# Input projection, attention and convolution mixing, output projection, residual and norm

A Trainium2 kernel in Tile, and a series of changes to it. Each change is traced through the code, then its result is given.

The kernel streams weight pieces through `load`, `split` and matmuls: `split` turns each float32 piece into a high and a low float32r half, and three matmuls per product add them up in PSUM. Eight input groups use either plain products or a seven-product scheme with `P1`, `P5`, `P7` and `P6`, and four output groups follow with the mixed rows in `mixh` and `mixl`. Attention, convolution and normalisation of each group run as tasks that `later` and `run_tasks` place between the pieces, with generators that yield a number of real pieces (all but "x", "m" and "k"). Tiles share few slots by tag, such as `cq`, `cb0`, `cb1`, `u2` and the eight PSUM banks, so code order decides whether a slot is free in time. From `top[0] + 1` to `n - 8` the loop stands inside `tc.manual_schedule()`, and Tile's dependencies place the waits.

## The inputs

The reference program's inputs, by name, type and shape:

~~~text
x: float32 [1, 256, 4096]
meta_tokens: float32 [16, 4096]
norm_g: float32 [1, 4096]
w_in: float32 [1, 4096, 16384]
conv_w: float32 [1, 3, 2048]
attn_norm_g: float32 [1, 2048]
conv_norm_g: float32 [1, 2048]
w_out: float32 [1, 4096, 4096]
final_norm_g: float32 [4096]
~~~

## The kernel

This version passes the check below. Parts that the changes do not touch are left out, as marked.

~~~python
import math
from contextlib import ExitStack
import concourse.bass as bass
import concourse.tile as tile
from concourse import mybir
from concourse._compat import with_exitstack
F32 = mybir.dt.float32
F32R = mybir.dt.float32r
I32 = mybir.dt.int32
AF = mybir.ActivationFunctionType
ALU = mybir.AluOpType
AX = mybir.AxisListType
P = 128
D = 4096
KC = D // P
SEQ = 256
META = 16
L = SEQ + META
XROW = 320
HEADS = 16
UNITS = 32
UNITS_PER = 16
GROUPS = 8
EPS = 1e-6
ZW = 416
NEG = -1.0e30
SEED = float(0x5F1FFFF9)
NA = 2.38924456
NB = 0.703952253
RS = -0.375 * NB
WARM = 10
LOADS, SPLITS, RING = 8, 5, 6
HELD = (1, 4, 7, 10, 13)
LENT = (2, 5, 8, 11, 14, 15, 6, 3, 9)
SJ = (2, 1, 5, 4, 8, 11, 7, 14, 15, 10, 6, 13, 3, 9)
OUT_ORDERS = (
    (0, 1, 2, 3, 4, 5, 6, 7, 8, 9, 12, 14, 10, 15, 11, 13),
    (0, 1, 2, 3, 8, 4, 9, 5, 10, 6, 11, 7, 12, 14, 13, 15),
    (0, 1, 8, 2, 9, 3, 10, 4, 11, 5, 12, 6, 13, 7, 14, 15),
    (0, 1, 8, 2, 9, 3, 10, 4, 11, 5, 12, 6, 13, 7, 14, 15),
)
OUT_SJ = (8, 9, 10, 11, 12, 13)
MIXED = {(0, "A"): 1, (1, "B"): 2, (3, "A"): 3, (6, "B"): 4, (7, "B"): 6, (10, "A"): 5}
def hwid(g):
    return 384 if g == GROUPS + 3 else 512
def sevens(g):
    return OUT_SJ[1:3] if g == GROUPS else OUT_SJ if g > GROUPS else SJ if g else ()
def seven(g, j):
    return j in sevens(g)
def in_pieces():
    out, zone = [], []
    def pair(g, j):
        for q in "ABTU" if seven(g, j) else "AB":
            out.append((q, g, j))
    def block(u, b, kcs):
        for kc in kcs:
            out.append(("p", (u, b), kc))
    def blocks_of(g, pairs):
        return [(2 * g + u, b, kcs) for u, b in pairs for kcs in ((0, 1), (2, 3))]
    first = ((0, 0), (0, 1), (0, 2), (0, 3), (1, 0), (1, 1), (1, 2))
    last = ((1, 3),)
    for g in range(GROUPS):
        plain = [j for j in range(KC // 2) if not seven(g, j)]
        left = blocks_of(g - 1, last) if g else []
        for n, j in enumerate(plain):
            if left:
                block(*left.pop(0))
            pair(g, j)
            if g == 0 and 4 <= j < 13:
                out.append(("x", j - 4))
        zone += [("R", g)] * (len(out) - len(zone))
        todo = blocks_of(g, first)
        for j in sevens(g):
            pair(g, j)
            block(*todo.pop(0))
        for t in todo:
            block(*t)
        zone += [("S", g)] * (len(out) - len(zone))
    for i, t in enumerate(blocks_of(GROUPS - 1, last)):
        block(*t)
        if i:
            out.append(("m", 0))
    zone += [("Z", GROUPS - 1)] * (len(out) - len(zone))
    return out, zone
G0, CW0, AG0, CG0, NPAR = 0, 32, 80, 96, 112
@with_exitstack
def kernel_body(ctx, tc, xt, xin, xm, par, fg, w1, w2, out):
    nc = tc.nc
    const = ctx.enter_context(tc.tile_pool(name="const", bufs=1))
    wk = ctx.enter_context(tc.tile_pool(name="wk", bufs=1))
    wp = ctx.enter_context(tc.tile_pool(name="wp", bufs=4))
    wp.tile([P, 56], F32, name="pad_w", bufs=1)
    wk.tile([P, 32], F32, name="pad_wk")
    pp = ctx.enter_context(tc.tile_pool(name="pp", bufs=1, space=bass.MemoryType.PSUM))
    dp = ctx.enter_context(tc.tile_pool(name="dp", bufs=1, space=bass.MemoryType.DRAM))
# ... lines 96 to 98 left out
    def bank(nm, i=None):
        if i is None:
            i = free[0][turn[0] % len(free[0])]
            turn[0] += 1
        return pp.tile([P, 512], F32, tag=f"b{i}", name=nm)
    ones = wk.tile([P, P], F32, tag="zl0", name="ones")
# ... lines 105 to 108 left out
    pt = const.tile([P, NPAR], F32, name="pt")
    nc.sync.dma_start(out=pt, in_=par)
    pieces, zone = in_pieces()
    ends, fin, top = {}, {}, {}
    for i, p in enumerate(pieces):
        if p[0] == "p":
            ends[p[1]] = i
        elif p[0] in "ABTU":
            top[p[1]] = i
        if p[0] == "p" and zone[i][0] == "S":
            fin[p[1][0] // 2] = i
    n1 = len(pieces)
    for g in range(GROUPS, GROUPS + 4):
        for at_, j in enumerate(OUT_ORDERS[g - GROUPS]):
            for q in "ABTU" if seven(g, j) else "AB":
                pieces.append((q, g, j))
                if g == GROUPS and (at_, q) in MIXED:
                    pieces.append(("m", MIXED[at_, q]))
                if g == GROUPS + 1 and (at_, q) == (4, "A"):
                    pieces.append(("k", 6))
        fin[g] = len(pieces) - 1
    for kc in range(8):
        pieces.append(("o", 8, kc))
    n = len(pieces)
    real = [i for i, p in enumerate(pieces) if p[0] in "ABTUpo"]
    nth = {i: sum(k < i for k in real) for i in range(n)}
    where, c1, c2 = {}, 0, 0
    for i, p in enumerate(pieces):
        if p[0] in "pAB" and i < n1:
            where[i] = w1[c1]
            c1 += 1
        elif p[0] in "ABo":
            where[i] = w2[c2]
            c2 += 1
    sumd = {j: dp.tile([P, 2, 4, P], F32, name=f"sumd{j}") for j in LENT}
    mixd = [dp.tile([P, 4, SEQ], F32, name=f"mixd{g}") for g in range(GROUPS - 1)]
    ident = const.tile([P, P], F32, name="ident")
# ... lines 146 to 148 left out
    eight = const.tile([P, META], F32, name="eight")
# ... lines 150 to 154 left out
    at = const.tile([P, 4 * P], F32, name="at")
    nc.vector.memset(at[:, :P], 0.0)
    a3 = const.tile([META, P], F32, name="a3")
    nc.vector.memset(a3, 0.0)
    zmask = const.tile([P, L], F32, name="zmask")
# ... lines 160 to 162 left out
    one = const.tile([P, 1], F32, name="one")
    nc.vector.memset(one, 1.0)
    half = const.tile([P, 1], F32, name="half")
    nc.vector.memset(half, 0.5)
    rstd = const.tile([P, L], F32, name="rstd")
    rt = const.tile([P, 2], F32, name="rt")
    rq = const.tile([P, 2], F32, name="rq")
    rt2 = const.tile([P, 2], F32, name="rt2")
    fac = const.tile([P, 8], F32, name="fac")
    sq9 = const.tile([P, 9], F32, name="sq9")
    def rsqrt_raw(src, n, eps, x, y, t):
        v = nc.vector
        v.tensor_scalar(out=x, in0=src, scalar1=eps, scalar2=None, op0=ALU.add)
# ... lines 176 to 185 left out
    def small(nm):
        return [wk.tile([P, 8], F32, tag=f"sm{i}", name=f"{nm}{i}") for i in range(3)]
    xctx = ExitStack()
    xp = xctx.enter_context(tc.tile_pool(name="xp", bufs=1, side="right"))
    xs = [xp.tile([P, 4, 2, XROW], F32R, name=f"xs{j}") for j in range(8)]
    xp.tile([P, 40], F32, name="pad_x")
    sctx = ExitStack()
    sp = sctx.enter_context(tc.tile_pool(name="sp", bufs=1))
    S = {j: sp.tile([P, 2, 4, P], F32R, name=f"sum{j}") for j in HELD}
    xr = {}
    def load_x(j, parts=1):
        t = wk.tile([P, 2, L], F32, tag="cb0" if j % 2 else "cq", name=f"xr{j}")
        for i in range(parts):
            c = slice(2 * i // parts, 2 * (i + 1) // parts)
            nc.sync.dma_start(out=t[:, c, :], in_=xt[:, 2 * j + c.start:2 * j + c.stop, :])
        xr[j] = t
    def prep_x(j, parts=1):
        t = xr.pop(j)
        x = xs[j // 2][:, 2 * (j % 2):2 * (j % 2) + 2, :, :L]
        for i in range(2):
# ... lines 206 to 210 left out
            if parts == 2:
                nc.scalar.copy(out=x[:, i, 0, :], in_=t[:, i, :])
                nc.vector.tensor_tensor(out=x[:, i, 1, :], in0=t[:, i, :], in1=x[:, i, 0, :].bitcast(F32), op=ALU.subtract)
        if parts == 1:
            nc.scalar.copy(out=x[:, :, 0, :], in_=t)
            nc.vector.tensor_tensor(out=x[:, :, 1, :], in0=t, in1=x[:, :, 0, :].bitcast(F32), op=ALU.subtract)
        if j in HELD:
            token_sums(S[j], t[:, :, META:], j)
    def lent(j):
        return sp.tile([P, 2, 4, P], F32R, tag="lent", name=f"lent{j}", bufs=2)
    def late_sums(j):
        x = xs[j // 2][:, 2 * (j % 2):2 * (j % 2) + 2, :, META:L].bitcast(F32)
        t = wk.tile([P, 2, SEQ], F32, tag="cb1", name=f"xt{j}")
        nc.vector.tensor_tensor(out=t, in0=x[:, :, 0], in1=x[:, :, 1], op=ALU.add)
        d = lent(j)
        f = raw_sums(t, j)
        yield 3
        nc.scalar.copy(out=d[:, 0], in_=f)
        yield 1
        nc.vector.tensor_tensor(out=d[:, 1], in0=f, in1=d[:, 0].bitcast(F32), op=ALU.subtract)
        yield 1
        nc.sync.dma_start(out=sumd[j], in_=d.bitcast(F32))
    def kept_sums(d, t, j):
        f = raw_sums(t, f"o{j}", V)
        yield 1
        nc.scalar.copy(out=d[:, 0], in_=f)
        yield 1
        nc.vector.tensor_tensor(out=d[:, 1], in0=f, in1=d[:, 0].bitcast(F32), op=ALU.subtract)
    def raw_sums(t, j, v=nc.gpsimd):
        a11, a21 = t[:, 0, :P], t[:, 0, P:]
        a12, a22 = t[:, 1, :P], t[:, 1, P:]
        f = wk.tile([P, 4, P], F32, tag="u2", name=f"sf{j}", bufs=2)
        v.tensor_tensor(out=f[:, 0, :], in0=a21, in1=a22, op=ALU.subtract)
        v.tensor_tensor(out=f[:, 2, :], in0=a11, in1=a21, op=ALU.subtract)
        v.tensor_tensor(out=f[:, 1, :], in0=f[:, 0, :], in1=a11, op=ALU.subtract)
        v.tensor_tensor(out=f[:, 3, :], in0=a12, in1=f[:, 1, :], op=ALU.add)
        return f
    def token_sums(dst, t, j):
        f = raw_sums(t, j)
        nc.scalar.copy(out=dst[:, 0], in_=f)
        nc.vector.tensor_tensor(out=dst[:, 1], in0=f, in1=dst[:, 0].bitcast(F32), op=ALU.subtract)
    mixh, mixl = [], []
    def open_mix(g0):
        if g0 == 0:
            sctx.close()
        mixp = ctx.enter_context(tc.tile_pool(name=f"mixp{g0}", bufs=1))
        mixh.extend(mixp.tile([P, 4, SEQ], F32R, name=f"mixh{g}") for g in range(g0, g0 + 4))
        mixl.extend(mixp.tile([P, 4, SEQ], F32R, name=f"mixl{g}") for g in range(g0, g0 + 4))
    raws, splits, S2 = {}, {}, {}
    def load(i):
        p = pieces[i]
        if p[0] in "TU":
            return
        if p[:2] == ("A", 0) and p[2] > 0:
            load_x(p[2])
        if p[0] == "A" and 0 < p[1] < GROUPS and p[2] in LENT and seven(*p[1:]):
            S[p[2]] = lent(p[2])
            nc.sync.dma_start(out=S[p[2]].bitcast(F32), in_=sumd[p[2]])
        t = wp.tile([P, 1024], F32, tag="raw", name=f"raw{i}", bufs=5)
        raws[i] = t
        if p[0] == "x":
            if p[1] < 8:
                r, c = divmod(p[1], 4)
                nc.sync.dma_start(out=t, in_=xin[r * P:(r + 1) * P, c * 1024:(c + 1) * 1024])
            else:
                nc.sync.dma_start(out=t[:, :512], in_=xm)
        elif p[0] in "mk":
            nc.sync.dma_start(out=t.rearrange("p (a b) -> p a b", a=4), in_=mixd[p[1]])
        elif i < 2:
            for h in range(2):
                nc.sync.dma_start(out=t[:, 512 * h:512 * h + 512], in_=where[i][:, 512 * h:512 * h + 512])
                if i == 0 and h == 0:
                    nc.sync.dma_start(out=xr[0][:, 1:, :], in_=xt[:, 1:2, :])
        else:
# ... lines 285 to 287 left out
    def split(i):
        p = pieces[i]
        if p[:2] == ("A", 0):
            prep_x(p[2], 2 if p[2] == 0 else 1)
# ... lines 292 to 294 left out
            w = 1024 if p[1] < 8 else 512
            nc.scalar.activation(out=t[:, :w], in_=t[:, :w], func=AF.Square, accum_out=sq9[:, p[1]:p[1] + 1])
            return
        if p[0] in "mk":
            t = raws.pop(i).rearrange("p (a b) -> p a b", a=4)
            if p[0] == "k":
                for q in range(2):
                    S2[12 + q] = wk.tile([P, 2, 4, P], F32R, tag="cb0" if q else "cq", name=f"osum{12 + q}")
                    later(now[0], kept_sums, S2[12 + q], t[:, 2 * q:2 * q + 2], 12 + q)
                return
            h, lo = mixh[p[1]], mixl[p[1]]
            nc.scalar.copy(out=h, in_=t)
            for q in range(2):
                j = 2 * p[1] + q
                if j in OUT_SJ and j < 12:
                    S2[j] = fgs["pool"].tile([P, 2, 4, P], F32R, tag=f"keep{j - 8}", name=f"osum{j}")
                    later(now[0], kept_sums, S2[j], t[:, 2 * q:2 * q + 2], j)
            return lambda: nc.vector.tensor_tensor(out=lo, in0=t, in1=h.bitcast(F32), op=ALU.subtract)
        t = sums.pop(p) if p[0] in "TU" else raws.pop(i)
        two = p[0] in "AB" and seven(p[1], p[2])
        hw = hwid(p[1]) if p[0] in "ABTU" else 512
        w = hw if two and p[0] == "B" else 2 * hw
        if n - 8 <= i < n - RING:
            h, lo = (fgs["pool"].tile([P, 1024], F32R, tag=f"keep{2 * (i - n + 8) + q}", name=f"keep{i}_{q}")
                     for q in range(2))
        else:
            h = wp.tile([P, 1024], F32R, tag="wh", name=f"wh{i}", bufs=RING)
            lo = wp.tile([P, 1024], F32R, tag="wl", name=f"wl{i}", bufs=RING)
        splits[i] = (h, lo)
        def low(c):
            nc.vector.tensor_tensor(out=lo[:, c], in0=t[:, c], in1=h[:, c].bitcast(F32), op=ALU.subtract)
# ... lines 326 to 334 left out
        elif two:
            s = wp.tile([P, 1024], F32, tag="tt", name=f"t{i}", bufs=1)
            sums[("T",) + p[1:]], sums[("U",) + p[1:]] = s, t
        def rest():
            if not two or p[0] == "A":
                low(slice(0, w))
                return
            a = sums.pop(("A",) + p[1:])
            c1, c2 = slice(0, hw), slice(hw, 2 * hw)
            nc.vector.tensor_tensor(out=s[:, :2 * hw].rearrange("p (a b) -> p a b", a=2),
                                    in0=a[:, :2 * hw].rearrange("p (a b) -> p a b", a=2),
                                    in1=t[:, c2].unsqueeze(1).broadcast_to([P, 2, hw]), op=ALU.add)
            nc.vector.tensor_tensor(out=t[:, c2], in0=a[:, c2], in1=s[:, c1], op=ALU.add)
            low(c1)
            nc.vector.tensor_tensor(out=t[:, c1], in0=t[:, c1], in1=t[:, c2], op=ALU.add)
        return rest
    psum = {}
    def mm_k(ps, b, k, h, lo):
        x = xs[k // 4][:, k % 4, :, :L]
        s = 0 if b < 2 else META - 2
        o = ps[:, s:L]
        nc.tensor.matmul(out=o, lhsT=h, rhs=x[:, 0, s:], start=k == 0, stop=False)
        nc.tensor.matmul(out=o, lhsT=h, rhs=x[:, 1, s:], start=False, stop=False)
        nc.tensor.matmul(out=o, lhsT=lo, rhs=x[:, 0, s:], start=False, stop=k == KC - 1)
    def mm_p(key, j, a, h, lo):
        o = psum[key][:, :hwid(key[0])]
        last = left[key] == 1
        nc.tensor.matmul(out=o, lhsT=a[1], rhs=h, start=key not in begun, stop=False)
        begun.add(key)
        nc.tensor.matmul(out=o, lhsT=a[0], rhs=h, start=False, stop=False)
        nc.tensor.matmul(out=o, lhsT=a[0], rhs=lo, start=False, stop=last)
        left[key] -= 1
    begun, left = set(), {}
    D11, D12, D21, D22, P1, P5, P7, P6 = range(8)
    USES = {"A": (P1, D12), "B": (D11,), "T": (P5, P7), "U": (D21, P6)}
    def works(i):
        _, g, j = pieces[i]
        lo_, hi_ = slice(0, hwid(g)), slice(hwid(g), 2 * hwid(g))
        def a(t, kk):
            k = 2 * j + kk
            if g >= GROUPS:
                return [m[k // 4][:, k % 4, t * P:(t + 1) * P] for m in (mixh, mixl)]
            return [xs[k // 4][:, k % 4, q, META + t * P:META + (t + 1) * P] for q in range(2)]
        if not seven(g, j):
            return {"A": ((D11, a(0, 0), lo_), (D21, a(1, 0), lo_), (D12, a(0, 1), hi_), (D22, a(1, 1), hi_)),
                    "B": ((D11, a(0, 1), lo_), (D21, a(1, 1), lo_), (D12, a(0, 0), hi_), (D22, a(1, 0), hi_))}
        def s(q):
            t = (S2 if g >= GROUPS else S)[j]
            return [t[:, 0, q - 1], t[:, 1, q - 1]]
        return {"A": ((P1, a(0, 0), lo_), (D12, s(4), hi_)), "B": ((D11, a(0, 1), lo_),),
                "T": ((P5, s(1), lo_), (P7, s(3), hi_)), "U": ((D21, a(1, 1), lo_), (P6, s(2), hi_))}
    for q, g, j in (p for p in pieces if p[0] in "ABTU"):
        for o in USES[q] if seven(g, j) else (D11, D21, D12, D22):
            left[g, o] = left.get((g, o), 0) + 1
    def mm_in(i):
        p = pieces[i]
        if p[0] in "xmk":
            return
        wh, wl = splits.pop(i)
        if p[0] == "p":
            _, (u, b), kc = p
            if kc == 0:
                psum[u, b, "p"] = bank(f"mm{u}_{b}", block_bank(i))
            for kk in range(8):
                c = slice(kk * P, (kk + 1) * P)
                mm_k(psum[u, b, "p"], b, kc * 8 + kk, wh[:, c], wl[:, c])
            return
        for q, st, c in works(i)[p[0]]:
            key = p[1], q
            if key not in begun:
                psum[key] = bank(f"P{q}_{p[1]}", (q + 4 * p[1]) % 8)
            mm_p(key, p[2], st, wh[:, c], wl[:, c])
    def block_bank(i):
        kind, g = zone[i]
        (u, b), d = pieces[i][1], 4 * (g % 2)
        if kind == "R":
            return 4 - d
        if kind == "Z":
            return d
        return d + D22 if g else (4, 5, 6, 0, 1, 2, 4)[4 * u + b]
    def spare(i):
        kind, g = zone[i] if i < n1 else ("Z", GROUPS - 1)
        d = 4 * (g % 2)
        if kind == "R":
            return [(4 - d + q) % 8 for q in (3, 1, 2)] if g else [7]
        if kind == "Z":
            return [d + 3, d + 1, d + 2]
        return [d + D22] if g else [7]
    tasks, now = [], [0]
    def later(at, fn, *args):
        tasks.append((at, fn, args))
    def run_tasks(i):
        while True:
            ready = [t for t in tasks if t[0] <= i]
            if not ready:
                return
            t = min(ready, key=lambda t: t[0])
            tasks.remove(t)
            g = t[2] if t[1] is None else t[1](*t[2])
            if g is not None:
                k = next(g, None)
                if k is not None:
                    tasks.append((after(i, k), None, g))
    V, A, G, T = nc.vector, nc.scalar, nc.gpsimd, nc.tensor
    def finish_stats():
        sst = wk.tile([P, 8], F32, tag="sm3", name="sst")
# ... lines 441 to 443 left out
        rep = wk.tile([P, 3, P], F32, tag="u2", name="rep", bufs=2)
        for i in range(3):
            V.tensor_scalar(out=rep[:, i, :], in0=ones, scalar1=sst[:, i:i + 1], scalar2=None, op0=ALU.mult)
        ss = bank("ss_x")
        T.matmul(out=ss[:, :META], lhsT=rep[:, 2, :], rhs=eight, start=True, stop=True)
        T.matmul(out=ss[:, META:META + P], lhsT=rep[:, 0, :], rhs=ident, start=True, stop=True)
        T.matmul(out=ss[:, META + P:L], lhsT=rep[:, 1, :], rhs=ident, start=True, stop=True)
        m = wk.tile([P, L], F32, tag="zm", name="xmean")
        V.tensor_scalar(out=m, in0=ss[:, :L], scalar1=1.0 / 32.0, scalar2=None, op0=ALU.mult)
        x, y, t = (wk.tile([P, L], F32, tag=q, name=f"st{q}", bufs=2 if q == "u2" else 1) for q in ("u2", "zl0", "kT1"))
# ... lines 454 to 460 left out
        for q in range(4):
            V.tensor_scalar(out=fac[:, 2 * q:2 * q + 2], in0=rt if q < 2 else rt2, scalar1=RS, scalar2=None,
                            op0=ALU.mult)
    def blocks(dst, src, n, i, engines):
        d = dst.rearrange("p (c x) -> p c x", c=n)
        s = src.rearrange("p (c x) -> p c x", c=n)
        for j in range(4):
            e = engines[(i + j) % len(engines)]
            e(out=d[32 * j:32 * j + 32, :, 32 * i:32 * i + 32], in_=s[32 * i:32 * i + 32, :, 32 * j:32 * j + 32])
    cy = {}
    def k_block(u, src):
        kt = wk.tile([P, L], F32, tag=f"kT{u % 2}", name=f"kT{u}")
        V.tensor_tensor(out=kt, in0=src, in1=rstd, op=ALU.mult)
        hd[u, "k"] = kt
    def v_block(u, src, at_):
        vt = wk.tile([P, L + META], F32, tag="vt", name=f"vt{u}")
        G.memset(vt[:, L:L + META], 0.0)
        V.tensor_tensor(out=vt[:, :L], in0=src, in1=rstd, op=ALU.mult)
        def vtrans():
            y = wk.tile([P, 416], F32, tag="zs", name=f"yv{u}")
            V.transpose(out=y[:, :L + META], in_=vt[:, :L + META])
            yield 1
            vv = wk.tile([P, 2 * P], F32, tag=f"vv{u % 2}", name=f"vv{u}")
            for i in range(4):
                blocks(vv, y[:, :2 * P], 2, i, (A.copy,))
                yield 1
            v3 = wk.tile([META, P], F32, tag=f"v3{u % 2}", name=f"v3{u}")
            for i in range(4):
                A.copy(out=v3[:, 32 * i:32 * i + 32], in_=y[32 * i:32 * i + META, 2 * P:2 * P + 32])
            hd[u, "v"] = (vv, v3)
        later(at_, vtrans)
    def c_block(u, src):
        c = wk.tile([P, SEQ + 2], F32, tag="cc", name=f"cc{u}")
        V.tensor_tensor(out=c, in0=src, in1=rstd[:, META - 2:], op=ALU.mult)
        hd[u, "c"] = c
    def h_block(u, src, at_):
        c = hd.pop((u, "c"))
        V.tensor_tensor(out=c, in0=src, in1=c, op=ALU.mult)
        def conv():
            V.tensor_tensor(out=c, in0=c, in1=rstd[:, META - 2:], op=ALU.mult)
            yield 1
            y = wk.tile([P, SEQ], F32, tag=f"cy{u % 2}", name=f"cy{u}")
            w = [pt[:, CW0 + 3 * u + i:CW0 + 3 * u + i + 1] for i in range(3)]
            A.mul(out=y, in_=c[:, 0:SEQ], mul=w[0])
            yield 1
            V.scalar_tensor_tensor(out=y, in0=c[:, 1:SEQ + 1], scalar=w[1], in1=y, op0=ALU.mult, op1=ALU.add)
            V.scalar_tensor_tensor(out=y, in0=c[:, 2:SEQ + 2], scalar=w[2], in1=y, op0=ALU.mult, op1=ALU.add)
            cy[u] = y
        later(at_, conv)
    def plain_block(u, b, e):
        ps = psum.pop((u, b, "p"))
        if b == 0:
            k_block(u, ps[:, :L])
        elif b == 1:
            v_block(u, ps[:, :L], after(e, 1))
        elif b == 2:
            c_block(u, ps[:, META - 2:L])
        else:
            h_block(u, ps[:, META - 2:L], after(e, 1 if u % 2 else 8))
    gr = {}
    def open_rows(g):
        cb = wk.tile([P, 2, 512], F32, tag=f"cb{g % 2}", name=f"cb{g}")
        gr[g] = dict(cb=cb)
        if g:
            A.copy(out=cb[:, 1], in_=psum.pop((g, D22)))
    def evict(g):
        s = gr[g]
        cq = s["cq"] = wk.tile([P, 2, 512], F32, tag="cq", name=f"cq{g}")
        cb = s["cb"]
        if g:
            p1, p5, p7, p6 = (psum.pop((g, q)) for q in (P1, P5, P7, P6))
            A.copy(out=cq[:, 0], in_=p1)
            V.tensor_tensor(out=cb[:, 0], in0=p6, in1=cq[:, 0], op=ALU.add)
            V.tensor_tensor(out=cq[:, 1], in0=p7, in1=cb[:, 0], op=ALU.add)
            V.tensor_tensor(out=cb[:, 1], in0=p5, in1=cb[:, 1], op=ALU.add)
            V.tensor_tensor(out=cb[:, 0], in0=p5, in1=cb[:, 0], op=ALU.subtract)
# ... lines 537 to 547 left out
    def silu(g, q):
        z = gr[g][q][1]
        s = wk.tile([P, 2, 2, P], F32, tag="u2", name=f"sg{q}{g}", bufs=2)
        for t in range(2):
            A.activation(out=s[:, t], in_=z[:, t], func=AF.Sigmoid, scale=rt[:, t:t + 1])
            G.tensor_tensor(out=z[:, t], in0=z[:, t], in1=s[:, t], op=ALU.mult)
    def conv_out(g):
        bb, z = gr[g]["c"]
        for t in range(2):
            G.tensor_tensor(out=z[:, t], in0=z[:, t], in1=bb[:, t], op=ALU.mult)
            for u in range(2):
                y = cy[2 * g + u].rearrange("p (t x) -> p t x", t=2)
                G.tensor_tensor(out=z[:, t, u], in0=z[:, t, u], in1=y[:, t], op=ALU.mult)
    def squares(g, q):
        y = gr[g][q][1]
        if "ss" not in gr[g]:
            gr[g]["ss"] = wk.tile([P, 8], F32, tag="sm3", name=f"ss{g}")
        ss = gr[g]["ss"]
        j = wk.tile([P, P], F32, tag="junk", name=f"j{q}{g}")
        f = 0 if q == "h" else 4
        for t in range(2):
            for u in range(2):
                c = f + 2 * u + t
                A.activation(out=j, in_=y[:, t, u], func=AF.Square, scale=(rt if q == "h" else rt2)[:, t:t + 1],
                             accum_out=ss[:, c:c + 1])
    def norm(g):
        ss = gr[g]["ss"]
        V.tensor_scalar(out=ss, in0=ss, scalar1=1.0 / P, scalar2=None, op0=ALU.mult)
        r = rsqrt_raw(ss, 8, EPS, *small(f"n{g}_"))
        V.tensor_tensor(out=ss, in0=r, in1=fac, op=ALU.mult)
        for f, q in ((0, "h"), (4, "c")):
            yield 1
            y = gr[g][q][1]
            for t in range(2):
                for u in range(2):
                    c = f + 2 * u + t
                    A.mul(out=y[:, t, u], in_=y[:, t, u], mul=ss[:, c:c + 1])
    def mix_t(g, q, u, o):
        y = gr[g][q][1]
        for t in range(2):
            T.transpose(out=o[:, t * P:(t + 1) * P], in_=y[:, t, u], identity=ident)
    def mix_out(g, q, us, o):
        m0 = 0 if q == "h" else 2
        gc = AG0 if q == "h" else CG0
        for i, u in enumerate(us):
            p = o[:, i * SEQ:(i + 1) * SEQ]
            gn = pt[:, gc + 2 * g + u:gc + 2 * g + u + 1]
            if g < GROUPS - 1:
                m = wk.tile([P, SEQ], F32, tag="u2", name=f"mf{q}{g}_{u}", bufs=2)
                A.mul(out=m, in_=p, mul=gn)
                A.dma_start(out=mixd[g][:, m0 + u, :], in_=m)
            else:
                h, lo = mixh[g][:, m0 + u, :], mixl[g][:, m0 + u, :]
                A.mul(out=h, in_=p, mul=gn)
                V.scalar_tensor_tensor(out=lo, in0=p, scalar=gn, in1=h.bitcast(F32), op0=ALU.mult, op1=ALU.subtract)
    def q_t(g):
        q = gr[g]["h"][0]
        o = bank(f"qT{g}")
        for u in range(2):
            for t in range(2):
                c = (2 * u + t) * P
                T.transpose(out=o[:, c:c + P], in_=q[:, t, u], identity=ident)
        yield 1
        A.copy(out=q, in_=o.rearrange("p (u t x) -> p t u x", u=2, t=2))
    def scores(g):
# ... lines 613 to 620 left out
        for u in range(2):
            zm[u] = (wk.tile([P, 512], F32, tag="u2", name=f"zm{g}_{u}", bufs=2) if u else
                     wk.tile([P, 448], F32, tag="zm", name=f"zm{g}_{u}"))[:, :ZW]
            l[u] = wk.tile([P, 448], F32, tag=f"zl{u}", name=f"zl{g}_{u}")[:, :ZW]
# ... lines 625 to 635 left out
    def weights(g, u):
        zm, l = gr[g].pop(("z", u))
        s = wk.tile([P, 416], F32, tag="zs", name=f"zs{g}_{u}")
# ... lines 639 to 642 left out
        V.tensor_tensor(out=s, in0=zm, in1=l, op=ALU.subtract)
        yield 1
        za = wk.tile([P, 512], F32, tag="u2", name=f"za{g}_{u}", bufs=2) if u else wk.tile([P, 448], F32, tag="zm", name=f"za{g}_{u}")
        za = za[:, :448]
# ... lines 647 to 649 left out
        A.activation(out=za[:, :P], in_=s[:, 272:400], func=AF.Exp)
        A.activation(out=za[:, 3 * P:3 * P + META], in_=s[:, P:P + META], func=AF.Exp)
        A.activation(out=za[:, 3 * P + 32:3 * P + 32 + META], in_=s[:, 400:], func=AF.Exp)
        gr[g]["za", u] = za
    def trans(g, u):
        za = gr[g].pop(("za", u))
        y = wk.tile([P, 448], F32, tag=f"zl{u}", name=f"ya{g}_{u}")
        V.transpose(out=y, in_=za)
        yield 1
        for i in range(4):
            blocks(at[:, P:], y[:, :3 * P], 3, i, (A.copy,) if g < GROUPS - 1 else (A.copy, V.tensor_copy))
            if i < 3 and (g < GROUPS - 1 or i == 1):
                yield 1
        V.tensor_copy(out=at[:META, P - META:P], in_=y[96:96 + META, 400:416])
        V.tensor_copy(out=a3[:, P - META:], in_=y[96:96 + META, 432:448])
    def po_mm(g, u, o):
        vv, v3 = hd[2 * g + u, "v"]
        T.matmul(out=o[:, :P], lhsT=at[:, 2 * P:3 * P], rhs=vv[:, :P], start=True, stop=False)
        T.matmul(out=o[:, :P], lhsT=at[:, :P], rhs=vv[:, P:], start=False, stop=True)
        T.matmul(out=o[:, P:SEQ], lhsT=at[:, 3 * P:], rhs=vv[:, :P], start=True, stop=False)
        T.matmul(out=o[:, P:SEQ], lhsT=at[:, P:2 * P], rhs=vv[:, P:], start=False, stop=False)
        T.matmul(out=o[:, P:SEQ], lhsT=a3, rhs=v3, start=False, stop=True)
    def po_out(g, u, o):
        gt = gr[g]["h"][1][:, :, u]
        V.tensor_tensor(out=gt, in0=o[:, :SEQ].rearrange("p (t x) -> p t x", t=2), in1=gt, op=ALU.mult)
    def conv_t(us):
        o = bank(f"ct{us[0]}")
        for n, u in enumerate(us):
            for t in range(2):
                T.transpose(out=o[:, n * SEQ + t * P:n * SEQ + (t + 1) * P], in_=cy[u][:, t * P:(t + 1) * P], identity=ident)
        yield 1
        for n, u in enumerate(us):
            A.copy(out=cy[u], in_=o[:, n * SEQ:(n + 1) * SEQ])
    def po(g, u):
        o = bank(f"po{g}_{u}")
        po_mm(g, u, o)
        yield 1
        po_out(g, u, o)
    def mix(g, q):
        o = bank(f"mx{q}{g}")
        for u in range(2):
            mix_t(g, q, u, o[:, u * SEQ:(u + 1) * SEQ])
        yield 1
        mix_out(g, q, (0, 1), o)
    def after(i, k):
        return real[min(nth[i] + k, len(real) - 1)]
    def slot(g, c):
        return pieces.index(("B", g, sevens(g)[c]))
    def plan_group(g):
        f = fin[g]
        e = ends[2 * g + 1, 3]
        end = g == GROUPS - 1
        later(after(f, 1), silu, g, "h")
        later(after(f, 2), q_t, g)
        later(after(f, 2), silu, g, "c")
        later(after(f, 4), scores, g)
        later(after(f, 7), weights, g, 0)
        later(after(f, 9), weights, g, 1)
        later(after(f, 9), trans, g, 0)
        if end:
            later(after(e, 5), conv_t, (2 * g, 2 * g + 1))
            later(after(e, 7), conv_out, g)
            later(after(f, 12), po, g, 0)
            later(after(f, 12), trans, g, 1)
            later(after(f, 16), po, g, 1)
            later(after(f, 17), squares, g, "c")
            later(after(f, 18), squares, g, "h")
            later(after(f, 19), norm, g)
            later(after(f, 21), mix, g, "h")
            later(after(f, 22), mix, g, "c")
            return
        t = [slot(g + 1, c) for c in range(len(SJ))]
        later(t[2], po, g, 0)
        later(after(t[2], 1), trans, g, 1)
        later(t[4], po, g, 1)
        later(t[5], squares, g, "h")
        later(t[6], conv_t, (2 * g, 2 * g + 1))
        later(after(t[6], 2), conv_out, g)
        later(after(t[7], 2), squares, g, "c")
        later(t[8], norm, g)
        later(t[10], mix, g, "h")
        later(t[12], mix, g, "c")
    res, fgs, acc, sqs = [], {}, [], []
    def open_tail():
        hd["w_out"] = True
        xctx.close()
        open_mix(4)
        tp = ctx.enter_context(tc.tile_pool(name="tp", bufs=1, side="right"))
        res.extend(tp.tile([P, D], F32, name=f"res{t}") for t in range(2))
        acc.extend(tp.tile([P, 1], F32, name=f"acc{t}") for t in range(2))
        sqs.extend(tp.tile([P, 1], F32, name=f"sq{t}") for t in range(4))
        fgs["pool"] = tp
        for q in range(4):
            tp.tile([P, 1024], F32R, tag=f"keep{q}", name=f"none{q}")
        tp.tile([P, 22], F32, name="pad_k")
    def cols(nb):
        return (nb * 512, 512) if nb < 6 else (3072 + (nb - 6) * 384, 384 if nb < 8 else 256)
    def load_res(nb):
        c, w = cols(nb)
        for t in range(2):
            nc.sync.dma_start(out=res[t][:, c:c + w], in_=xin[t * P:(t + 1) * P, c:c + w])
        if nb % 2 == 0:
            fgs["tile"] = wk.tile([P, 1024], F32, tag="cb1", name=f"fg{nb}")
        o = 512 * (nb % 2)
        f = fgs["tile"][:, o:o + w]
        nc.sync.dma_start(out=f, in_=fg[:, c:c + w].broadcast_to([P, w]))
        fgs[nb] = f
    def out_sums(g):
# ... lines 758 to 760 left out
        s = wk.tile([P, 512], F32, tag="u2", name=f"os{g}", bufs=2)[:, :hw]
# ... lines 762 to 789 left out
    def out_block(nb, t):
        c, w = cols(nb)
        r = res[t][:, c:c + w]
        y = wk.tile([P, 512], F32, tag="u2", name=f"y{nb}_{t}", bufs=2)[:, :w]
# ... lines 794 to 803 left out
    def out_blocks(g):
        nb = 2 * (g - GROUPS)
        for q, b, t in ((D11, 0, 0), (D12, 1, 0), (D21, 0, 1), (D22, 1, 1)):
            psum["o", nb + b, t] = psum.pop((g, q))
        for b in range(2):
            for t in range(2):
                out_block(nb + b, t)
    def add_up(nb, t, q):
        V.tensor_tensor(out=acc[t], in0=acc[t], in1=q, op=ALU.add)
        if nb == 7:
            V.tensor_scalar(out=acc[t], in0=acc[t], scalar1=1.0 / D, scalar2=EPS, op0=ALU.mult, op1=ALU.add)
    def finish(t):
        x, xb, y, ys, u = (const.tile([P, 1], F32, name=f"fin{t}_{i}") for i in range(5))
# ... lines 817 to 836 left out
    load_x0 = wk.tile([P, 2, L], F32, tag="cq", name="xr0")
    nc.sync.dma_start(out=load_x0[:, :1, :], in_=xt[:, :1, :])
    xr[0] = load_x0
    loaded, halved = 0, 0
    for g in range(GROUPS):
        plan_group(g)
    for q, j in enumerate(LENT):
        later(after(top[0], 5 * q // 2 + 1), late_sums, j)
    tasks.sort(key=lambda t: t[0])
    later(top[0], finish_stats)
    plain_end = {g: max(i for i in range(n1) if pieces[i][0] == "B" and pieces[i][1] == g and not seven(*pieces[i][1:]))
                 for g in range(GROUPS)}
    rest = []
    def lows():
        while rest:
            rest.pop(0)()
    for i in range(1 - SPLITS, n):
# ... lines 854 to 857 left out
        until = min(i + SPLITS + ahead + 1, n)
        if i == top[0] + 1:
            fixed = ExitStack()
            fixed.enter_context(tc.manual_schedule())
        if i == n - 8:
            fixed.close()
        now[0] = i
        p = pieces[max(i, 0)]
        if i >= 0:
            if "all" not in hd:
                free[0] = spare(i)
            if i < n1 or p[0] in "ABTUmk":
                mm_in(i)
        while halved < until:
            lows()
            r = split(halved)
            halved += 1
            if r:
                rest.append(r)
        if i <= top[0]:
            lows()
        if i < 0:
            continue
        if i < n1:
            if p[0] == "p" and p[2] == 3:
                later(i + 1, plain_block, *p[1], i)
            if i in plain_end.values():
                later(i + 1, open_rows, p[1])
            if i in top.values():
                later(i + 1, evict, p[1])
                if p[1] == GROUPS - 1:
                    open_mix(0)
            if i == n1 - 1:
                open_tail()
        elif p[0] in "ABTUmk":
            g = p[1]
            if p[0] == "U" and p[2] == sevens(g)[-1]:
                later(i + 1, out_sums, g)
            for q, j in enumerate((12, 14) if g == GROUPS else (10, 6)):
                if p[0] == "B" and p[2] == j:
                    load_res(2 * (g - GROUPS) + q)
            if i == fin[g]:
                later(i + 1, out_blocks, g)
        elif p[0] == "o":
            if "all" not in hd:
                hd["all"], turn[0], free[0] = True, 0, list(range(8))
# ... lines 904 to 906 left out
            if kc == 3:
                load_res(nb)
            if kc == 7:
                for t in (0,) if final else (0, 1):
# ... lines 911 to 919 left out
def _w1(w_in, np):
# ... lines 921 to 924 left out
    for p in in_pieces()[0]:
# ... lines 926 to 931 left out
        elif p[0] == "p":
            (u, kind), kc = p[1:]
            out.append(kinds[kind][u][:, 8 * kc:8 * kc + 8].reshape(P, 1024))
    return np.ascontiguousarray(np.stack(out))
def kernel(**inputs):
# ... lines 937 to 944 left out
    w1 = _w1(w_in, np)
    w = w_out.reshape(2, GROUPS, 2, P, D).transpose(1, 0, 2, 3, 4).reshape(UNITS, P, D)
    out = []
    for c in range(0, 4096, 1024):
        hw = hwid(GROUPS + c // 1024)
        for j in OUT_ORDERS[c // 1024]:
            m1, m2 = w[2 * j], w[2 * j + 1]
            for a, b in ((m1, m2), (m2, m1)):
                t = np.zeros((P, 1024), w.dtype)
                t[:, :2 * hw] = np.concatenate([a[:, c:c + hw], b[:, c + hw:c + 2 * hw]], axis=1)
                out.append(t)
    thin = w[:, :, 3840:].reshape(8, 4, P, 256).transpose(0, 2, 1, 3).reshape(8, P, 1024)
    w2 = np.concatenate([np.stack(out), thin], axis=0)
# ... lines 958 to 963 left out
    arrays = {
        "xt": np.ascontiguousarray(xt),
        "xin": x,
        "xm": np.ascontiguousarray(meta.reshape(P, 512)),
        "par": np.ascontiguousarray(par),
        "fg": np.ascontiguousarray(np.asarray(inputs["final_norm_g"]).reshape(1, D)),
# ... lines 970 to 973 left out
    args = [nc.dram_tensor(n, a.shape, mybir.dt.from_np(a.dtype), kind="ExternalInput").ap()
            for n, a in arrays.items()]
    o = nc.dram_tensor("out", (SEQ, D), F32, kind="ExternalOutput").ap()
# ... lines 977 to 981 left out
~~~

## The check

Each version is built for the chip and then run in the instruction-level simulator with its race detector on. The run must end, and the outputs must be finite and agree with the reference within bounds. A version can fail by a data race (a PSUM bank conflict among them), a semaphore race, a deadlock, NaN or inf, wrong values, a read of memory that it has not written, or a refusal by the build. The simulator fills memory that was never written with NaN and refuses most reads of bytes that still belong to an earlier tile. Tile gives a tile its slot at its first write; tiles of one tag take their slots in the order in which the code first writes them, while other ready work may be reordered; a deadlock over slots is found when the kernel is built.

## Change 1, to the kernel above

~~~diff
--- before.py
+++ after.py
@@ -33,18 +33,14 @@
 HELD = (1, 4, 7, 10, 13)
 LENT = (2, 5, 8, 11, 14, 15, 6, 3, 9)
 SJ = (2, 1, 5, 4, 8, 11, 7, 14, 15, 10, 6, 13, 3, 9)
-OUT_ORDERS = (
-    (0, 1, 2, 3, 4, 5, 6, 7, 8, 9, 12, 14, 10, 15, 11, 13),
-    (0, 1, 2, 3, 8, 4, 9, 5, 10, 6, 11, 7, 12, 14, 13, 15),
-    (0, 1, 8, 2, 9, 3, 10, 4, 11, 5, 12, 6, 13, 7, 14, 15),
-    (0, 1, 8, 2, 9, 3, 10, 4, 11, 5, 12, 6, 13, 7, 14, 15),
-)
+OUT_ORDER = (0, 1, 8, 2, 9, 3, 10, 4, 11, 5, 12, 6, 13, 7, 14, 15)
+OUT_FIRST = (0, 1, 2, 3, 4, 5, 6, 7, 8, 12, 9, 14, 10, 15, 11, 13)
 OUT_SJ = (8, 9, 10, 11, 12, 13)
-MIXED = {(0, "A"): 1, (1, "B"): 2, (3, "A"): 3, (6, "B"): 4, (7, "B"): 6, (10, "A"): 5}
+MIXED = {(0, "A"): 1, (1, "B"): 2, (3, "A"): 3, (6, "B"): 4, (7, "B"): 6, (9, "A"): 5}
 def hwid(g):
     return 384 if g == GROUPS + 3 else 512
 def sevens(g):
-    return OUT_SJ[1:3] if g == GROUPS else OUT_SJ if g > GROUPS else SJ if g else ()
+    return OUT_SJ[1:4] if g == GROUPS else OUT_SJ if g > GROUPS else SJ if g else ()
 def seven(g, j):
     return j in sevens(g)
 def in_pieces():
@@ -119,12 +115,12 @@
             fin[p[1][0] // 2] = i
     n1 = len(pieces)
     for g in range(GROUPS, GROUPS + 4):
-        for at_, j in enumerate(OUT_ORDERS[g - GROUPS]):
+        for at_, j in enumerate(OUT_ORDER if g > GROUPS else OUT_FIRST):
             for q in "ABTU" if seven(g, j) else "AB":
                 pieces.append((q, g, j))
                 if g == GROUPS and (at_, q) in MIXED:
                     pieces.append(("m", MIXED[at_, q]))
-                if g == GROUPS + 1 and (at_, q) == (4, "A"):
+                if g == GROUPS and (at_, q) == (14, "A"):
                     pieces.append(("k", 6))
         fin[g] = len(pieces) - 1
     for kc in range(8):
@@ -224,22 +220,23 @@
         nc.vector.tensor_tensor(out=t, in0=x[:, :, 0], in1=x[:, :, 1], op=ALU.add)
         d = lent(j)
         f = raw_sums(t, j)
-        yield 3
+        yield 2
         nc.scalar.copy(out=d[:, 0], in_=f)
         yield 1
         nc.vector.tensor_tensor(out=d[:, 1], in0=f, in1=d[:, 0].bitcast(F32), op=ALU.subtract)
         yield 1
         nc.sync.dma_start(out=sumd[j], in_=d.bitcast(F32))
     def kept_sums(d, t, j):
-        f = raw_sums(t, f"o{j}", V)
-        yield 1
+        f = raw_sums(t, f"o{j}")
+        yield 2
         nc.scalar.copy(out=d[:, 0], in_=f)
         yield 1
         nc.vector.tensor_tensor(out=d[:, 1], in0=f, in1=d[:, 0].bitcast(F32), op=ALU.subtract)
-    def raw_sums(t, j, v=nc.gpsimd):
+    def raw_sums(t, j):
         a11, a21 = t[:, 0, :P], t[:, 0, P:]
         a12, a22 = t[:, 1, :P], t[:, 1, P:]
         f = wk.tile([P, 4, P], F32, tag="u2", name=f"sf{j}", bufs=2)
+        v = nc.gpsimd
         v.tensor_tensor(out=f[:, 0, :], in0=a21, in1=a22, op=ALU.subtract)
         v.tensor_tensor(out=f[:, 2, :], in0=a11, in1=a21, op=ALU.subtract)
         v.tensor_tensor(out=f[:, 1, :], in0=f[:, 0, :], in1=a11, op=ALU.subtract)
@@ -410,7 +407,7 @@
         if kind == "R":
             return 4 - d
         if kind == "Z":
-            return d
+            return d + 2 * ((2 * u + b) % 2)
         return d + D22 if g else (4, 5, 6, 0, 1, 2, 4)[4 * u + b]
     def spare(i):
         kind, g = zone[i] if i < n1 else ("Z", GROUPS - 1)
@@ -418,7 +415,7 @@
         if kind == "R":
             return [(4 - d + q) % 8 for q in (3, 1, 2)] if g else [7]
         if kind == "Z":
-            return [d + 3, d + 1, d + 2]
+            return [d + 3, d + 1]
         return [d + D22] if g else [7]
     tasks, now = [], [0]
     def later(at, fn, *args):
@@ -461,12 +458,11 @@
         for q in range(4):
             V.tensor_scalar(out=fac[:, 2 * q:2 * q + 2], in0=rt if q < 2 else rt2, scalar1=RS, scalar2=None,
                             op0=ALU.mult)
-    def blocks(dst, src, n, i, engines):
+    def blocks(dst, src, n, i):
         d = dst.rearrange("p (c x) -> p c x", c=n)
         s = src.rearrange("p (c x) -> p c x", c=n)
         for j in range(4):
-            e = engines[(i + j) % len(engines)]
-            e(out=d[32 * j:32 * j + 32, :, 32 * i:32 * i + 32], in_=s[32 * i:32 * i + 32, :, 32 * j:32 * j + 32])
+            A.copy(out=d[32 * j:32 * j + 32, :, 32 * i:32 * i + 32], in_=s[32 * i:32 * i + 32, :, 32 * j:32 * j + 32])
     cy = {}
     def k_block(u, src):
         kt = wk.tile([P, L], F32, tag=f"kT{u % 2}", name=f"kT{u}")
@@ -482,7 +478,7 @@
             yield 1
             vv = wk.tile([P, 2 * P], F32, tag=f"vv{u % 2}", name=f"vv{u}")
             for i in range(4):
-                blocks(vv, y[:, :2 * P], 2, i, (A.copy,))
+                blocks(vv, y[:, :2 * P], 2, i)
                 yield 1
             v3 = wk.tile([META, P], F32, tag=f"v3{u % 2}", name=f"v3{u}")
             for i in range(4):
@@ -516,7 +512,7 @@
         elif b == 2:
             c_block(u, ps[:, META - 2:L])
         else:
-            h_block(u, ps[:, META - 2:L], after(e, 1 if u % 2 else 8))
+            h_block(u, ps[:, META - 2:L], after(e, 1))
     gr = {}
     def open_rows(g):
         cb = wk.tile([P, 2, 512], F32, tag=f"cb{g % 2}", name=f"cb{g}")
@@ -657,7 +653,7 @@
         V.transpose(out=y, in_=za)
         yield 1
         for i in range(4):
-            blocks(at[:, P:], y[:, :3 * P], 3, i, (A.copy,) if g < GROUPS - 1 else (A.copy, V.tensor_copy))
+            blocks(at[:, P:], y[:, :3 * P], 3, i)
             if i < 3 and (g < GROUPS - 1 or i == 1):
                 yield 1
         V.tensor_copy(out=at[:META, P - META:P], in_=y[96:96 + META, 400:416])
@@ -893,9 +889,9 @@
             g = p[1]
             if p[0] == "U" and p[2] == sevens(g)[-1]:
                 later(i + 1, out_sums, g)
-            for q, j in enumerate((12, 14) if g == GROUPS else (10, 6)):
-                if p[0] == "B" and p[2] == j:
-                    load_res(2 * (g - GROUPS) + q)
+            late = (14, 15) if g == GROUPS else (10, 6)
+            if p[0] == "B" and p[2] in late:
+                load_res(2 * (g - GROUPS) + late.index(p[2]))
             if i == fin[g]:
                 later(i + 1, out_blocks, g)
         elif p[0] == "o":
@@ -947,7 +943,7 @@
     out = []
     for c in range(0, 4096, 1024):
         hw = hwid(GROUPS + c // 1024)
-        for j in OUT_ORDERS[c // 1024]:
+        for j in OUT_ORDER if c else OUT_FIRST:
             m1, m2 = w[2 * j], w[2 * j + 1]
             for a, b in ((m1, m2), (m2, m1)):
                 t = np.zeros((P, 1024), w.dtype)
~~~

The change uses two output orders with one more seven-product pair in the first output group, moves the "k" piece there, puts `kept_sums` on GPSIMD, and alters banks and task times. Two things are to be checked: whether `block_bank` and `spare` hand out each zone "Z" bank only after its earlier reader, and whether `cq` and `cb0` are free before `osum12` and `osum13` are first written.

In zone "Z", `g` is 7 and `d` is 4, so block `(15, 3)` takes bank 4 + 2 = 6 and `spare` gives 7 and 5. Banks 5 and 6 held D12 and D21 of group 7, whose `evict` is queued for `top[7] + 1`; the block starts at `top[7] + 3`. Bank 7 held block `(15, 2)`, read by `plain_block` at `fin[7] + 1`; `q_t` draws a bank at `after(f, 2)`. In real pieces after `fin[7]`, `h_block` reads bank 6 before 5 and the last `mix_out` reads at 23. Group 8 first writes banks 4 to 7 from 25 on, with pair 9. Each reader comes first.

`("k", 6)` follows A of pair 11, at 37, and is split `SPLITS` = 5 pieces earlier, at 33. `kept_sums` yields 2, so `osum12` and `osum13` are first written at 35. `mix_t` finishes with `cq7` by 22. `cb6`, in `cb0`, was last read by `mix(6, "c")` at `slot(7, 12)`. Both slots are free. `fg0` takes `cb1` at 30, also after 22.

Verdict: it passes the check.

Result: the version passed the check.

## Change 2, on top of change 1

~~~diff
--- before.py
+++ after.py
@@ -696,35 +696,27 @@
         e = ends[2 * g + 1, 3]
         end = g == GROUPS - 1
         later(after(f, 1), silu, g, "h")
-        later(after(f, 2), q_t, g)
+        later(after(f, 1), q_t, g)
         later(after(f, 2), silu, g, "c")
-        later(after(f, 4), scores, g)
-        later(after(f, 7), weights, g, 0)
-        later(after(f, 9), weights, g, 1)
-        later(after(f, 9), trans, g, 0)
+        later(after(f, 3), scores, g)
+        for u, at_ in enumerate(((6, 8, 11), (8, 10, 14))):
+            for k, fn in zip(at_, (weights, trans, po)):
+                later(after(f, k), fn, g, u)
+        later(after(f, 16), squares, g, "h")
         if end:
-            later(after(e, 5), conv_t, (2 * g, 2 * g + 1))
-            later(after(e, 7), conv_out, g)
-            later(after(f, 12), po, g, 0)
-            later(after(f, 12), trans, g, 1)
-            later(after(f, 16), po, g, 1)
+            later(after(e, 4), conv_t, (2 * g, 2 * g + 1))
+            later(after(e, 6), conv_out, g)
             later(after(f, 17), squares, g, "c")
-            later(after(f, 18), squares, g, "h")
-            later(after(f, 19), norm, g)
-            later(after(f, 21), mix, g, "h")
-            later(after(f, 22), mix, g, "c")
+            later(after(f, 18), norm, g)
+            later(after(f, 20), mix, g, "h")
+            later(after(f, 21), mix, g, "c")
             return
-        t = [slot(g + 1, c) for c in range(len(SJ))]
-        later(t[2], po, g, 0)
-        later(after(t[2], 1), trans, g, 1)
-        later(t[4], po, g, 1)
-        later(t[5], squares, g, "h")
-        later(t[6], conv_t, (2 * g, 2 * g + 1))
-        later(after(t[6], 2), conv_out, g)
-        later(after(t[7], 2), squares, g, "c")
-        later(t[8], norm, g)
-        later(t[10], mix, g, "h")
-        later(t[12], mix, g, "c")
+        later(slot(g + 1, 2), conv_t, (2 * g, 2 * g + 1))
+        later(after(slot(g + 1, 2), 2), conv_out, g)
+        later(slot(g + 1, 5), squares, g, "c")
+        later(slot(g + 1, 6), norm, g)
+        later(slot(g + 1, 8), mix, g, "h")
+        later(slot(g + 1, 10), mix, g, "c")
     res, fgs, acc, sqs = [], {}, [], []
     def open_tail():
         hd["w_out"] = True
@@ -837,7 +829,7 @@
     for g in range(GROUPS):
         plan_group(g)
     for q, j in enumerate(LENT):
-        later(after(top[0], 5 * q // 2 + 1), late_sums, j)
+        later(after(top[0], 3 * q + 1), late_sums, j)
     tasks.sort(key=lambda t: t[0])
     later(top[0], finish_stats)
     plain_end = {g: max(i for i in range(n1) if pieces[i][0] == "B" and pieces[i][1] == g and not seven(*pieces[i][1:]))
~~~

The change moves each group's attention and convolution tasks earlier, timing `weights`, `trans` and `po` for both units from `fin[g]`, and spaces `late_sums` three pieces apart. Two things are to be checked: whether each `po_mm` is emitted after all of its own `trans` writes to `at` and `a3` and before the next unit's, and whether the `u2` tiles of `late_sums` and group 0's tasks release in order.

Count real pieces after `fin[0]`. `trans` of unit 0 starts at 8 and writes its four `blocks` at 9, 10, 11 and 12; `po` of unit 0 stands at 11, before the last one. That is a fault which only a run would show. At the second place the last `late_sums` starts at `after(top[0], 25)` and last reads its `u2` tile at 28, which is `fin[0]`; `silu` follows, so these release in order.

The build stops at a third place. Group 1's block `(2, 0)` opens bank `d + D22` = 7 at 13, multiplies kc 2 and 3 at 19 and 20, and is read by `plain_block` after that. `po` of unit 1 stands at 14, where `spare` offers only bank 7, one slot.

Under `tc.manual_schedule()` TensorE keeps code order, and the Trainium skill's PSUM page has MATMULs start in program order. `po_mm` waits for bank 7, the matmuls of 19 and 20 wait behind `po_mm`, and bank 7 waits for them. The circle deadlocks the build before any value exists.

Verdict: it deadlocks.

Result: the version deadlocked.

~~~text
DeadlockException: Deadlock detected!
Tile raw94_2472 (needed by I-2473, InstDMACopy from kernel.py::283) is waiting for a slot of tag 'raw' of pool 'wp' (bufs=5); all of that tag's slots are held by raw87_2297, raw88_2329, raw89_2355, raw90_2390, raw93_2456.
Tile po0_1_2419 (needed by I-2420, InstMatmult from kernel.py::663) is waiting for a slot of tag 'b7' of pool 'pp' (bufs=1); all of that tag's slots are held by mm2_0_2357.
If the tiles on a line above must be live at the same time, raise bufs= for their tag or give some of them another tag.
  line 965, in kernel: with tile.TileContext(nc) as tc:
~~~

## Change 3, on top of change 1

~~~diff
--- before.py
+++ after.py
@@ -36,7 +36,7 @@
 OUT_ORDER = (0, 1, 8, 2, 9, 3, 10, 4, 11, 5, 12, 6, 13, 7, 14, 15)
 OUT_FIRST = (0, 1, 2, 3, 4, 5, 6, 7, 8, 12, 9, 14, 10, 15, 11, 13)
 OUT_SJ = (8, 9, 10, 11, 12, 13)
-MIXED = {(0, "A"): 1, (1, "B"): 2, (3, "A"): 3, (6, "B"): 4, (7, "B"): 6, (9, "A"): 5}
+MIXED = {(0, "A"): 1, (1, "B"): 2, (3, "A"): 3, (5, "A"): 4, (6, "B"): 6, (8, "A"): 5}
 def hwid(g):
     return 384 if g == GROUPS + 3 else 512
 def sevens(g):
~~~

The change places the `m` pieces for mixes 4, 6 and 5 earlier in the first output group. Two things are to be checked: whether the `u2` slots that the earlier `kept_sums` tiles take can be released by group 7's `weights` and `trans` without a cycle, and whether `mixd`, the upper `mixh` and `mixl` tiles and `fgs["pool"]` are ready when the moved pieces are loaded and split.

`m` 4 follows A of pair 5 and is split five pieces earlier, between real pieces 11 and 12 after `fin[7]`. `kept_sums` then writes two `u2` tiles. `za` of unit 1 has held one of the two slots since 10, and `V.transpose` in `trans` reads it at 12. The first sum takes the free slot and the second waits for that transpose, whose input the code writes at 10, and the sums have no reader before 14. No circle forms. The sums are copied at 14 and subtracted at 15. `m` 5 is split at 18 and its sums are done at 21; `k` asks for `u2` at 33 and `out_sums` at 41.

The last of the `mixd` stores, for group 6, follows `mix(6, "c")` at `slot(7, 12)`, before `fin[7]`; the moved loads all come after `n1`. `open_tail` runs at `n1 - 1` and opens `mixh` 4 to 7 and `fgs["pool"]`; the first moved split is ten pieces later. Splits fall near 11, at 15 and at 18, while pairs 8, 12 and 10 first read at 21, 23 and 31.

Verdict: it passes the check.

Result: the version passed the check.

## Change 4, on top of change 1

~~~diff
--- before.py
+++ after.py
@@ -33,10 +33,10 @@
 HELD = (1, 4, 7, 10, 13)
 LENT = (2, 5, 8, 11, 14, 15, 6, 3, 9)
 SJ = (2, 1, 5, 4, 8, 11, 7, 14, 15, 10, 6, 13, 3, 9)
-OUT_ORDER = (0, 1, 8, 2, 9, 3, 10, 4, 11, 5, 12, 6, 13, 7, 14, 15)
-OUT_FIRST = (0, 1, 2, 3, 4, 5, 6, 7, 8, 12, 9, 14, 10, 15, 11, 13)
+OUT_ORDER = (0, 1, 2, 3, 8, 4, 9, 5, 10, 6, 11, 7, 12, 13, 14, 15)
+OUT_FIRST = (0, 1, 2, 3, 4, 5, 6, 7, 8, 9, 14, 10, 15, 11, 12, 13)
 OUT_SJ = (8, 9, 10, 11, 12, 13)
-MIXED = {(0, "A"): 1, (1, "B"): 2, (3, "A"): 3, (6, "B"): 4, (7, "B"): 6, (9, "A"): 5}
+MIXED = {(0, "A"): 1, (1, "B"): 2, (3, "A"): 3, (5, "B"): 4, (7, "B"): 5, (11, "A"): 6}
 def hwid(g):
     return 384 if g == GROUPS + 3 else 512
 def sevens(g):
@@ -120,8 +120,6 @@
                 pieces.append((q, g, j))
                 if g == GROUPS and (at_, q) in MIXED:
                     pieces.append(("m", MIXED[at_, q]))
-                if g == GROUPS and (at_, q) == (14, "A"):
-                    pieces.append(("k", 6))
         fin[g] = len(pieces) - 1
     for kc in range(8):
         pieces.append(("o", 8, kc))
@@ -271,7 +269,7 @@
                 nc.sync.dma_start(out=t, in_=xin[r * P:(r + 1) * P, c * 1024:(c + 1) * 1024])
             else:
                 nc.sync.dma_start(out=t[:, :512], in_=xm)
-        elif p[0] in "mk":
+        elif p[0] == "m":
             nc.sync.dma_start(out=t.rearrange("p (a b) -> p a b", a=4), in_=mixd[p[1]])
         elif i < 2:
             for h in range(2):
@@ -292,19 +290,17 @@
             w = 1024 if p[1] < 8 else 512
             nc.scalar.activation(out=t[:, :w], in_=t[:, :w], func=AF.Square, accum_out=sq9[:, p[1]:p[1] + 1])
             return
-        if p[0] in "mk":
+        if p[0] == "m":
             t = raws.pop(i).rearrange("p (a b) -> p a b", a=4)
-            if p[0] == "k":
-                for q in range(2):
-                    S2[12 + q] = wk.tile([P, 2, 4, P], F32R, tag="cb0" if q else "cq", name=f"osum{12 + q}")
-                    later(now[0], kept_sums, S2[12 + q], t[:, 2 * q:2 * q + 2], 12 + q)
-                return
             h, lo = mixh[p[1]], mixl[p[1]]
             nc.scalar.copy(out=h, in_=t)
             for q in range(2):
                 j = 2 * p[1] + q
-                if j in OUT_SJ and j < 12:
-                    S2[j] = fgs["pool"].tile([P, 2, 4, P], F32R, tag=f"keep{j - 8}", name=f"osum{j}")
+                if j in OUT_SJ:
+                    if j < 12:
+                        S2[j] = fgs["pool"].tile([P, 2, 4, P], F32R, tag=f"keep{j - 8}", name=f"osum{j}")
+                    else:
+                        S2[j] = wk.tile([P, 2, 4, P], F32R, tag="cq" if j == 12 else "cb0", name=f"osum{j}")
                     later(now[0], kept_sums, S2[j], t[:, 2 * q:2 * q + 2], j)
             return lambda: nc.vector.tensor_tensor(out=lo, in0=t, in1=h.bitcast(F32), op=ALU.subtract)
         t = sums.pop(p) if p[0] in "TU" else raws.pop(i)
@@ -385,7 +381,7 @@
             left[g, o] = left.get((g, o), 0) + 1
     def mm_in(i):
         p = pieces[i]
-        if p[0] in "xmk":
+        if p[0] in "xm":
             return
         wh, wl = splits.pop(i)
         if p[0] == "p":
@@ -696,23 +692,23 @@
         e = ends[2 * g + 1, 3]
         end = g == GROUPS - 1
         later(after(f, 1), silu, g, "h")
-        later(after(f, 2), q_t, g)
+        later(after(f, 1), q_t, g)
         later(after(f, 2), silu, g, "c")
-        later(after(f, 4), scores, g)
-        later(after(f, 7), weights, g, 0)
-        later(after(f, 9), weights, g, 1)
-        later(after(f, 9), trans, g, 0)
+        later(after(f, 3), scores, g)
+        later(after(f, 6), weights, g, 0)
+        later(after(f, 8), weights, g, 1)
+        later(after(f, 8), trans, g, 0)
         if end:
             later(after(e, 5), conv_t, (2 * g, 2 * g + 1))
             later(after(e, 7), conv_out, g)
-            later(after(f, 12), po, g, 0)
-            later(after(f, 12), trans, g, 1)
-            later(after(f, 16), po, g, 1)
+            later(after(f, 11), po, g, 0)
+            later(after(f, 11), trans, g, 1)
+            later(after(f, 14), po, g, 1)
+            later(after(f, 16), squares, g, "h")
             later(after(f, 17), squares, g, "c")
-            later(after(f, 18), squares, g, "h")
-            later(after(f, 19), norm, g)
-            later(after(f, 21), mix, g, "h")
-            later(after(f, 22), mix, g, "c")
+            later(after(f, 18), norm, g)
+            later(after(f, 20), mix, g, "h")
+            later(after(f, 21), mix, g, "c")
             return
         t = [slot(g + 1, c) for c in range(len(SJ))]
         later(t[2], po, g, 0)
@@ -721,8 +717,8 @@
         later(t[5], squares, g, "h")
         later(t[6], conv_t, (2 * g, 2 * g + 1))
         later(after(t[6], 2), conv_out, g)
-        later(after(t[7], 2), squares, g, "c")
-        later(t[8], norm, g)
+        later(t[8], squares, g, "c")
+        later(t[9], norm, g)
         later(t[10], mix, g, "h")
         later(t[12], mix, g, "c")
     res, fgs, acc, sqs = [], {}, [], []
@@ -862,7 +858,7 @@
         if i >= 0:
             if "all" not in hd:
                 free[0] = spare(i)
-            if i < n1 or p[0] in "ABTUmk":
+            if i < n1 or p[0] in "ABTUm":
                 mm_in(i)
         while halved < until:
             lows()
@@ -885,13 +881,12 @@
                     open_mix(0)
             if i == n1 - 1:
                 open_tail()
-        elif p[0] in "ABTUmk":
+        elif p[0] in "ABTUm":
             g = p[1]
             if p[0] == "U" and p[2] == sevens(g)[-1]:
                 later(i + 1, out_sums, g)
-            late = (14, 15) if g == GROUPS else (10, 6)
-            if p[0] == "B" and p[2] in late:
-                load_res(2 * (g - GROUPS) + late.index(p[2]))
+            if p[0] == "B" and p[2] in (10, 6):
+                load_res(2 * (g - GROUPS) + (p[2] == (6 if g > GROUPS else 10)))
             if i == fin[g]:
                 later(i + 1, out_blocks, g)
         elif p[0] == "o":
~~~

The change reorders the output pairs, drops the "k" piece so that mix 6's `m` piece makes `osum12` and `osum13`, shifts several group tasks, and loads residuals at pairs 6 and 10. Two things are to be checked: whether `load_res` can take `cb1` for `fg0` while group 7's tail finishes, and whether `cq` and `cb0` have had their last readers before `osum12` and `osum13` are written.

`load_res(0)` stands at B of pair 6, real piece 18 after `fin[7]`, and `fg0` needs the one `cb1` slot of `cb7`. Loads run `LOADS` = 8 pieces ahead, so T of pair 9 is the last piece covered before it. U has no load, so the first weight load behind `fg0` on `nc.sync` is A of pair 14, split at 22. `norm` starts at 18 and scales "h" at 19 and "c" at 20; `mix_t` reads them at 20 and 21. None of this needs that load, and `mix` of "c" draws the other of the two spare banks. `cb7` is released and `fg0` proceeds.

`m` 6 follows A of pair 10 and is split five pieces earlier, at 25. `kept_sums` yields 2, so `osum12` and `osum13` are first written at 27. `cq7` has no reader after 21, and `cb6`, in `cb0`, was last read by `mix(6, "c")` at `slot(7, 12)`. The sums' `u2` tiles are released at 28, before `out_sums` at 39.

Verdict: it passes the check.

Result: the version passed the check.
